# A change to a kernel

A Trainium2 kernel in raw Bass. Each change is traced through the code before it is run; then its result is given, and at the end why.

## The inputs

From the reference program:

~~~python
D_MODEL = 2048
BATCH = 1
SEQ = 256
DEPTH = 1
CHUNK = 64
MLSTM_HEADS = 8
MLSTM_WIDTH = D_MODEL
MLSTM_HEAD_DIM = MLSTM_WIDTH // MLSTM_HEADS
QK_CONV_WIDTH = 4
POOL_GROUPS = 4
POOL_WIDTH = D_MODEL // 2
POOL_GROUP_DIM = POOL_WIDTH // POOL_GROUPS
POOL_WINDOWS = (2, 4, 8, 16)
RMS_EPS = 1e-6
IN_SPLITS = (MLSTM_WIDTH, MLSTM_WIDTH, MLSTM_WIDTH, MLSTM_WIDTH, MLSTM_WIDTH,
             MLSTM_HEADS, MLSTM_HEADS, POOL_WIDTH, POOL_WIDTH, D_MODEL, D_MODEL)
IN_WIDTH = 5 * MLSTM_WIDTH + 2 * MLSTM_HEADS + 2 * POOL_WIDTH + 2 * D_MODEL
N_META = 16
D_MIX = D_MODEL
Q_BLOCK = 128
ROPE_THETA = 10000.0
A_HEADS = 8
A_QK_DIM = 64
A_V_DIM = 2 * A_QK_DIM
A_WIDTH = A_HEADS * A_V_DIM
B_HEADS = 8
B_Q_LORA = 512
B_KV_LORA = 256
B_NOPE = 128
B_ROPE = 64
B_V_DIM = 128
B_WIDTH = B_HEADS * B_V_DIM
A_Q_COLS = A_HEADS * 2 * A_QK_DIM
A_K_COLS = A_HEADS * 2 * A_QK_DIM
A_V_COLS = A_WIDTH
A_G_COLS = A_WIDTH
B_CQ_COLS = B_Q_LORA
B_CKV_COLS = B_KV_LORA
def setup_inputs(seed=0):
    out = dict(first_inputs(seed))
    for name, value in second_inputs(seed + 1).items():
        if name != "x":
            out[name + "_2"] = value
    return out
def setup_inputs(seed=0):
    import zlib
    import numpy as np
    out = dict(_drawn_inputs(seed))
    spreads = {}
    factors = {'mlstm_i_bias': 64.0,
     'qk_conv_b': 8.0,
     'mlstm_norm_w': 2.725,
     'attn_norm_w_2': 6.274,
     'diff_lambda_2': 2.871,
     'diff_subln_w_2': 32.357,
     'mla_q_norm_w_2': 8.0,
     'mla_kv_norm_w_2': 8.0,
     'final_norm_w_2': 8.195}
    for name, (base, spread) in spreads.items():
        noise = np.random.default_rng([zlib.crc32(name.encode()), seed]).standard_normal(out[name].shape)
        drawn = base * np.exp(spread * noise) if base else spread * noise
        out[name] = jnp.asarray(drawn.astype(out[name].dtype))
    for name, factor in factors.items():
        out[name] = (out[name] * factor).astype(out[name].dtype)
    return out
~~~

## The kernel

This version passes the check below. Parts that the changes do not touch are left out, as marked.

~~~python
import math
import numpy as np
import concourse.bass as bass
from concourse import mybir
F32 = mybir.dt.float32
F32R = mybir.dt.float32r
ACT = mybir.ActivationFunctionType
ALU = mybir.AluOpType
AX = mybir.AxisListType
P = 128
D = 2048
S = 256
META = 16
L2 = S + META
KC = D // P
TOK = S // P
H = 8
HD = D // H
VW = HD + 1
EPS = 1e-6
LAM0 = 0.8 - 0.6 * math.exp(-0.3 * 0)
MLA_SCALE = (128 + 64) ** -0.5
COLS = 512
SLOT_KC = 2
SLOT = SLOT_KC * COLS
RING = 4
LEAD = 3
GROUP = KC // SLOT_KC
STAGES = (
    ("QK", ("qk", "qk"), 4),
    ("V", ("v", "v"), 2),
    ("OZ", ("o", "z"), 4),
    ("UZ", ("u", "zb"), 2),
    ("MG", ("ga", "pa", "gb", "pb"), 4),
    ("WO", ("wo", "wo"), 2),
    ("CKQ", ("ckv", "cq"), 1),
    ("AK", ("ak", "ak"), 1),
    ("AV", ("av", "av"), 1),
    ("AQ", ("aq", "aq"), 1),
    ("UQ", ("uq", "uq", "ur"), 1),
    ("UKV", ("uk", "uk", "uv", "uv"), 1),
# ... lines 42 to 47 left out
def first_slots():
    at, out = 0, {}
    for name, kinds, times in STAGES:
        out[name] = at
# ... lines 52 to 57 stand in the diff
    return n // RING if isinstance(n, int) else (n - r) // RING
def align(n):
    return n + -n % 32
def packed(parts):
    at, out = 0, {}
    for name, n in parts:
        out[name] = (at, at + n)
        at += n
# ... lines 66 to 77 stand in the diff
    R_X, R_C, R_Y, R_Z, R_V, R_T = 49152, 83968, 116736, 149504, 165888, 182336
    KB4 = 4096
    def sb(name, shape, dt, offset):
        return nc.alloc_sbuf_tensor_at(name, shape, dt, offset=BASE + offset)
# ... lines 82 to 84 left out
    xh = sb("xh", [P, KC, S], F32R, R_X)
    xl = sb("xl", [P, KC, S], F32R, R_X + 16384)
# ... lines 87 to 89 left out
    xn = sb("xn", [P, TOK, D], F32, R_Y)
    xsq = sb("xsq", [P, TOK, D], F32, R_C)
# ... lines 92 to 97 left out
    dmat = sb("dmat", [P, 384], F32, R_Z + 3584)
    pt = sb("pt", [P, 384], F32, R_Z + 5120)
# ... lines 100 to 109 stand in the diff
    wa = sb("wa", [P, 4, META + S], F32, R_C + 4352)
    wb = sb("wb", [P, 4, META + S], F32, R_C + 8704)
# ... lines 112 to 116 left out
    T3 = T2 + align(4 * SMALL_W)
# ... lines 118 to 123 stand in the diff
    x2l = sb("x2l", [P, KC, L2], F32R, R_X + 17408)
# ... lines 125 to 127 left out
    metat = sb("metat", [P, KC, META], F32, R_V + 8192)
    aq = sb("aq", [P, H, S], F32, R_C)
    ak = sb("ak", [P, H, L2], F32, R_C + 8192)
# ... lines 131 to 138 left out
    ckvn = sb("ckvn", [P, 3, 384], F32, R_Z)
# ... lines 140 to 142 left out
    cqh = sb("cqh", [P, 4, S], F32R, R_V)
    cql = sb("cql", [P, 4, S], F32R, R_V + 4096)
# ... lines 145 to 154 left out
    pm = [sb(f"pm{b}", [P, KEYS], F32, W3 + 1664 * b) for b in range(2)]
# ... lines 156 to 161 left out
    ps = nc.alloc_psum_tensor("ps", [P, 8, 512], F32)
    def sm(name, a=0, n=None):
        lo, hi = SMALL[name]
        return small[:, lo + a:lo + a + (n or hi - lo - a)]
    def cn(name, a=0, n=None, p=P):
        lo, hi = CONST[name]
        return const[0:p, lo + a:lo + a + (n or hi - lo - a)]
    ident = cn("ident")
    def spread(ap, n):
        return ap.unsqueeze(2).to_broadcast([ap.shape[0], ap.shape[1], n])
    on = sb("on", [P, TOK, D], F32, R_Z)
    postw = sb("postw", [P, D], F32, R_X)
    xr = sb("xr", [P, TOK, D], F32, R_Y)
    sems = {}
    def sem(name):
        if name not in sems:
            sems[name] = ctx.enter_context(nc.semaphore(name))
        return sems[name]
# ... lines 180 to 183 left out
    psum_free = [sem("psum_free0"), sem("psum_free1")]
    def wait(eng, s, v):
        if not isinstance(v, int) or v > 0:
            eng.wait_ge(s, v)
    def group_numbers():
        at, outp = 0, {}
        for name, kinds, times in STAGES:
# ... lines 191 to 193 left out
    FIRST_G = group_numbers()
    def pe_group(pe, n, frees, out_at, moving, tiles, tokens, ring=0, kcs=KC, cols=COLS, before=None,
                 chunk=lambda kc: kc):
        hi, lo = moving
        for k in range(kcs // SLOT_KC):
# ... lines 199 to 208 stand in the diff
                kc = chunk(kc)
# ... lines 210 to 215 stand in the diff
                else:
                    two = tokens.stop - tokens.start <= S
# ... lines 218 to 223 stand in the diff
                                  skip_group_check=True)
                        last = pe.matmul(out_at(j), wl[r][:, c, f], hi[:, kc, tokens], start=False, stop=z,
                                         skip_group_check=True)
            last.then_inc(slots_done, 1)
    def half_bank(parity):
        return lambda j: ps[:, 2 * parity + j // 2, (j % 2) * S:(j % 2) * S + S]
    def whole_bank(first, width=COLS):
        return lambda m: ps[:, first + m, 0:width]
    def banks(parity):
        return ps[:, 2 * parity:2 * parity + 2, :].rearrange("p b (j s) -> p (b j) s", j=2)
# ... lines 234 to 241 stand in the diff
                                      sem("v_done"))
# ... lines 243 to 251 left out
    s_wosq, s_on, s_post, s_xr = sem("out_squares"), sem("out_scaled"), sem("post_w_in"), sem("x_again")
    s_t1, s_t2, s_x1, s_t3 = sem("tail_mean"), sem("tail_rstd"), sem("x1_done"), sem("tail")
    s_out = sem("stored")
    s_meta, s_mss, s_mms, s_mrs, s_mn, s_mt, s_mtc = (sem("meta_in"), sem("meta_squares"), sem("meta_mean"),
                                                      sem("meta_rstd"), sem("meta_normed"), sem("meta_turned"),
                                                      sem("meta_kept"))
    s_xkept, s_ss2, s_ms2, s_rs2, s_xs, s_xt2, s_xf2, s_xh2, s_xl2 = (
        sem("x1_kept"), sem("x1_squares"), sem("x1_mean"), sem("x1_rstd"), sem("x1_normed"), sem("x2_turned"),
        sem("x2_scaled"), sem("x2_high"), sem("x2_low"))
    s_ckc, s_cks, s_ckm, s_ckr, s_ckn, s_ckt, s_krs, s_krm, s_ckl, s_kpe = (
        sem("ckv_copied"), sem("ckv_squares"), sem("ckv_mean"), sem("ckv_rstd"), sem("ckv_normed"),
        sem("ckv_turned"), sem("kr_kept"), sem("kr_rotated"), sem("ckv_low"), sem("kpe_done"))
# ... lines 264 to 271 stand in the diff
        "queries", "scores_d", "scores_m", "max_d", "exp_d", "mix", "max_m", "exp_m", "turned_d", "kept_d",
        "sums_d", "squares", "mean", "rstd", "scale", "normed_d", "back_d", "out_d", "turned_m", "kept_m",
        "sums_m", "inverse_m", "normed_m", "back_m", "out_m")}
    s_og, s_oh, s_ol, s_fin, s_x1r, s_yn, s_ysq, s_t4, s_t5, s_t6 = (
        sem("out_gated"), sem("out_high"), sem("out_low"), sem("final_w_in"), sem("x1_back"), sem("y_summed"),
        sem("y_squares"), sem("y_mean"), sem("y_rstd"), sem("y_scaled"))
# ... lines 278 to 280 left out
    def _(sp):
        for m in range(TOK):
# ... lines 283 to 289 stand in the diff
        with sp.Fori(1, SLOTS // RING) as i:
            for r in range(RING):
                sp.wait_ge(split_done, i * RING + (r - RING + 1))
# ... lines 293 to 302 left out
        sp.wait_ge(s_xkept, 16)
        sp.wait_ge(s_out, 4 * 16)
    @block.tensor
# ... lines 306 to 321 stand in the diff
            off = 0
# ... lines 323 to 329 stand in the diff
                off += slots_of(kind)
        X, Y, Z = (xh, xl), (yh, yl), (zh, zl)
        def x_there(j, kind, k):
            pe.wait_ge(s_xl, (k * SLOT_KC + SLOT_KC - 1) // 4 + 1)
# ... lines 334 to 353 stand in the diff
            for m in range(TOK):
                last = turn(ps[:, 6, 16 * w + 8 * m:16 * w + 8 * m + 8], rows[:, row, m * P:(m + 1) * P], H)
# ... lines 356 to 416 left out
        uses = [FIRST_G["CKQ"] // 2, FIRST_G["CKQ"] // 2]
        X2 = (x2h, x2l)
        xtok = [slice(META, META + P), slice(META + P, L2)]
        pe.wait_ge(psum_free[0], uses[0])
# ... lines 421 to 445 stand in the diff
# ... lines 446 to 471 left out
        for stage in ("AK", "AV"):
            for j in range(2):
                pe_group(pe, FIRST[stage] + j * GROUP, both(), whole_bank(0, L2), X2, None, slice(0, L2),
# ... lines 475 to 486 stand in the diff
        n = FIRST["UKV"]
# ... lines 488 to 534 left out
        def quarter(p, k, odd):
# ... lines 536 to 557 left out
            if k == 3 and here:
# ... lines 559 to 562 left out
# ... lines 563 to 571 stand in the diff
        gate_group(3)
        for j in range(4):
            def out_there(k):
                if j == 0:
# ... lines 576 to 582 stand in the diff
        prev = None
        for name, kinds, times in STAGES:
# ... lines 585 to 617 left out
    def _(act):
        def drain():
            act.drain()
        def split(n, r):
            act.wait_ge(raw_in[r], 16 * slot_turn(n, r) + 16)
            wait(act, slots_done, n - RING + 1)
            act.activation(wh[r][:, :, :], raw[r][:, :, :], ACT.Copy).then_inc(wh_done, 1)
        act.sem_inc(s_htc, 1)
# ... lines 626 to 634 stand in the diff
        act.activation(wgh[:, :, :], wg[:, :, :], ACT.Copy).then_inc(s_wgh, 1)
        def evac(kind, k, i, j, done):
# ... lines 637 to 689 left out
            if kind == "wo" and k == 0:
# ... lines 691 to 693 left out
                for m in range(TOK):
                    last = act.activation(ps[:, 4 + m, :], ps[:, 2 * j + m, :], ACT.Square,
                                          accum_out=stat[:, 12 + 4 * m + q:13 + 4 * m + q])
                    drain()
                act.drain().then_inc(s_wosq, 1)
            if kind == "ckv" and k == 0:
                act.wait_ge(slots_done, done)
                act.activation(ckvn[:, 0:2, :], ps[:, 0:2, 0:384], ACT.Copy)
                act.activation(ckvn[:, 2, :], ps[:, 4, 0:384], ACT.Copy)
                act.drain().then_inc(psum_free[0], 1)
                for m in range(3):
                    act.activation(sqs[:, 0:S], ckvn[:, m, 0:S], ACT.Square, accum_out=stat[:, 30 + m:31 + m])
                    drain()
                act.drain().then_inc(s_cks, 1)
            if kind == "cq" and k == 0:
                act.wait_ge(slots_done, done)
                act.activation(cqn[:, :, :], ps[:, 2:4, :], ACT.Copy)
                act.drain().then_inc(psum_free[1], 1)
                for m in range(TOK):
                    act.activation(sqs[:, :], cqn[:, m, :], ACT.Square, accum_out=stat[:, 36 + m:37 + m])
                    drain()
                act.drain().then_inc(s_cqs, 1)
# ... lines 716 to 724 stand in the diff
                act.wait_ge(slots_done, done)
                to = aq if kind == "aq" else qn
                act.activation(to[:, 4 * j:4 * j + 4, :], banks(j), ACT.Copy).then_inc(psum_free[j], 1)
            if kind == "ur" and k == 0:
                act.wait_ge(slots_done, done)
                act.activation(work[1][:, :, :], banks(0), ACT.Copy)
                act.drain().then_inc(psum_free[0], 1)
                act.sem_inc(s_qpr, 1)
            if kind == "uv" and k == 0:
# ... lines 734 to 743 stand in the diff
                act.activation(work[0][:, :, :], gates[:, bass.ds(i * 4, 4), :], ACT.Sigmoid).then_inc(s_gs, 1)
            if kind == "w2" and k == 1:
                q = i * 2 + j
                act.wait_ge(s_yn, q + 1)
# ... lines 748 to 801 left out
        def attend(kind, k, i, j):
# ... lines 803 to 814 left out
            for turn, b in enumerate(OUT_ORDER):
                if isinstance(i, int) and (kind, k, i, j) == HIGH_AT[turn]:
                    act.wait_ge(s_og, turn + 1)
# ... lines 818 to 825 stand in the diff
                act.activation(rows[:, 1, :], rows[:, 1, :], ACT.Ln, bias=1.0).then_inc(s_gact, 1)
            if kind == "v" and i == 1 and j == 0 and k == 5:
                act.wait_ge(s_gB, 1)
                act.activation(rows[:, 2, :], rows[:, 2, :], ACT.Exp, scale=-1.0).then_inc(s_gthr, 1)
            if kind in ("o", "z"):
# ... lines 831 to 840 left out
                if k == 7:
                    act.wait_ge(s_ht, h + 1)
                    wait(act, s_y, i)
# ... lines 844 to 852 stand in the diff
                act.activation(x2h[:, 4 * b:4 * b + 4, META:L2], x2f[b % 2][:, :, :], ACT.Copy).then_inc(s_xh2, 1)
        run(act, split, evac, attend, {"CKQ": between})
    @block.vector
    def _(dve):
        tt, ts, stt = dve.tensor_tensor, dve.tensor_scalar, dve.scalar_tensor_tensor
        def drain():
            dve.drain()
        def split(n, r):
            dve.wait_ge(wh_done, n + 1)
            tt(wl[r][:, :, :], raw[r][:, :, :], wh[r][:, :, :].bitcast(F32), ALU.subtract).then_inc(split_done, 1)
        dve.wait_ge(s_ss, 1)
# ... lines 864 to 874 stand in the diff
            tt(xl[:, 4 * b:4 * b + 4, :], xf[b % 2][:, :, :], xh[:, 4 * b:4 * b + 4, :].bitcast(F32),
               ALU.subtract).then_inc(s_xl, 1)
        for b in range(4):
            dve.wait_ge(s_xt, b + 1)
            if b >= 2:
                dve.wait_ge(s_xl, b - 1)
            w = sm("norm_pre", 4 * b, 4)
            tt(xf[b % 2][:, :, :], ps[:, 2 * b:2 * b + 2, :].rearrange("p b (j s) -> p (b j) s", j=2), spread(w, S),
# ... lines 883 to 888 stand in the diff
        def split_high_low(hi, lo, src, s):
            dve.tensor_copy(hi, src)
            drain()
            tt(lo, src, hi.bitcast(F32), ALU.subtract).then_inc(s, 1)
        def evac(kind, k, i, j, done):
# ... lines 894 to 986 left out
# ... lines 987 to 992 stand in the diff
                   postw[:, c].unsqueeze(1).to_broadcast([P, TOK, COLS]), ALU.mult).then_inc(psum_free[j], 1)
            if kind == "ckv":
# ... lines 995 to 1025 left out
        def quarter(p, k, odd):
# ... lines 1027 to 1030 left out
            if k == 0:
# ... lines 1032 to 1035 left out
                if here:
# ... lines 1037 to 1041 left out
                    for t, (lo, w) in enumerate(segs):
# ... lines 1043 to 1056 stand in the diff
                    dve.reciprocal(stat[:, b + 12:b + 16], stat[:, b + 8:b + 12])
# ... lines 1058 to 1066 left out
                if first >= 1:
                    dve.wait_ge(pair["back_m"], p)
                    dve.tensor_copy(oall[:, bass.ds(p + H - 1, 1), :].rearrange("p o s -> p (o s)"),
                                    ps[:, 6, 0:S]).then_inc(pair["out_m"], 1)
# ... lines 1071 to 1076 stand in the diff
            if k == 3 and here:
                dve.wait_ge(pair["squares"], p + 1)
                ts(stat[:, b + 20:b + 22], stat[:, b + 18:b + 20], 1.0 / P, EPS, ALU.mult, ALU.add).then_inc(
                    pair["mean"], 1)
        def attend(kind, k, i, j):
# ... lines 1082 to 1134 left out
            if kind == "aq" and k == 5:
# ... lines 1136 to 1138 left out
                c = slice(j * COLS, (j + 1) * COLS)
# ... lines 1140 to 1146 stand in the diff
                   cn("sin", META, S).unsqueeze(1).to_broadcast(wide), ALU.mult)
                tt(qp[:, :, :], work[1][:, :, :], cn("cos", META, S).unsqueeze(1).to_broadcast(wide), ALU.mult)
                drain()
                tt(qp[:, :, :], qp[:, :, :], work[2][:, :, :], ALU.add).then_inc(s_qp, 1)
# ... lines 1151 to 1154 left out
            for turn, b in enumerate(OUT_ORDER):
                c = slice(4 * b, 4 * b + 4)
                if isinstance(i, int) and (kind, k, i, j) == HIGH_AT[turn]:
# ... lines 1158 to 1160 left out
                    dve.wait_ge(s_oh, turn + 1)
# ... lines 1162 to 1171 stand in the diff
                drain()
# ... lines 1173 to 1185 left out
            if kind in ("o", "z"):
# ... lines 1187 to 1211 left out
                if k == 6:
# ... lines 1213 to 1215 left out
                    for m in range(TOK):
# ... lines 1217 to 1240 stand in the diff
                   x2h[:, 4 * b:4 * b + 4, META:L2].bitcast(F32), ALU.subtract).then_inc(s_xl2, 1)
            for b in range(4):
                dve.wait_ge(s_xt2, b + 1)
# ... lines 1244 to 1260 left out
                op0=ALU.mult, op1=ALU.mult).then_inc(s_t6, 1)
# ... lines 1262 to 1269 stand in the diff
        def set_down(h):
            e = const[0:H, h:h + 1] if isinstance(h, int) else const[0:H, bass.ds(h, 1)]
            pool.tensor_tensor(mrow[:, :], rows[:, 0, :], e.to_broadcast([H, S]), ALU.mult).then_inc(s_kst, 1)
            pool.tensor_copy(kst[:, :, :], qk[:, bass.ds(h * 2 + KC, 2), :]).then_inc(s_kst, 1)
# ... lines 1274 to 1287 left out
        pool.wait_ge(slots_done, FIRST["WO"])
        pool.dma_start(postw[:, :], post_w).then_inc(s_post, 16)
# ... lines 1290 to 1304 stand in the diff
        pool.tensor_tensor(stat[:, 38:40], stat[:, 36:38], half, ALU.pow).then_inc(s_cqr, 1)
        def set_queries(p):
            pool.tensor_copy(qst[1][:, :], qn[:, bass.ds(p, 1), :].rearrange("p o s -> p (o s)")).then_inc(
                pair["queries"], 1)
            pool.drain()
# ... lines 1310 to 1317 left out
        def pair_rstd(p, odd):
            b = 64 + 40 * odd
# ... lines 1320 to 1326 stand in the diff
        set_queries(0)
# ... lines 1328 to 1348 left out
def small_array(v):
    a = np.zeros((P, SMALL_W), np.float32)
    def put(name, m):
        lo, hi = SMALL[name]
        a[:m.shape[0], lo:hi] = m
# ... lines 1354 to 1360 left out
    put("kvnorm", v["mla_kv_norm_w_2"].reshape(2, P).T)
# ... lines 1362 to 1368 stand in the diff
    def put(name, m):
        lo, hi = CONST[name]
        a[:m.shape[0], lo:hi] = m
# ... lines 1372 to 1385 left out
    put("slope", np.tile(slopes, (P, 1)))
    half = 32
    ang = (np.arange(L2, dtype=np.float32)[None, :]
           * (np.float32(10000.0) ** (-np.arange(half, dtype=np.float32) / half))[:, None]).astype(np.float32)
    put("cos", np.tile(np.cos(ang), (4, 1)))
    put("sin", np.tile(np.sin(ang), (4, 1)))
    r = np.zeros((P, P))
    for b in (0, 64):
        for f in range(half):
# ... lines 1395 to 1401 stand in the diff
        k, n = w.shape
        return w.reshape(k // (SLOT_KC * P), SLOT_KC, P, n // COLS, COLS).transpose(3, 0, 2, 1, 4)
    w_in, w2 = v["w_in"].reshape(D, -1), v["w_in_2"].reshape(D, -1)
# ... lines 1405 to 1408 left out
    wo = groups(v["w_out"].reshape(D, D))
    aq, ak, av, ag = (groups(w2[:, i * 1024:(i + 1) * 1024]) for i in range(4))
    cq, bg = groups(w2[:, 4096:4608]), groups(w2[:, 4928:5952])
    kr = w2[:, 4864:4928]
    ckv = groups(np.concatenate([w2[:, 4608:4864], kr, kr, np.zeros((D, 128), w2.dtype)], 1))
    uq = v["w_uq_2"].reshape(512, H, 192)
    uqn, uqr = groups(uq[:, :, :P].reshape(512, 1024)), groups(uq[:, :, P:].reshape(512, 512))
    ukv = v["w_ukv_2"].reshape(256, H, 2, P)
    uk, uv = groups(ukv[:, :, 0].reshape(256, 1024)), groups(ukv[:, :, 1].reshape(256, 1024))
    w2o = groups(v["w_out_2"].reshape(4, D // 4, D)[list(OUT_ORDER)].reshape(D, D))
    order = [*q, *k, *vv]
    for i in range(4):
        order += [o[i], z[i]]
    for i in range(2):
        order += [u[i], zb[i]]
    for i in range(4):
        order += [ga[i], pa[i], gb[i], pb[i]]
    order += [*wo, *ckv, *cq, *ak, *av, *aq, *uqn, *uqr, *uk, *uv, *ag, *bg, *w2o]
    return np.concatenate(order)
def kernel(**v):
    from contextlib import ExitStack
# ... lines 1430 to 1432 left out
    w_in = v["w_in"].reshape(D, -1)
    arrays = {
# ... lines 1435 to 1441 stand in the diff
        "post_w": np.tile(v["norm_post_w"].reshape(1, D), (P, 1)),
        "final_w": np.tile(v["final_norm_w_2"].reshape(1, D), (P, 1)),
# ... lines 1444 to 1452 left out
~~~

## The check

Each version is built for the chip and then run in the instruction-level simulator with its race detector on. The run must end, and the outputs must be finite and agree with the reference within bounds. A version can fail by a data race, a semaphore race, a deadlock, NaN or inf, wrong values, a read of memory that it has not written, or a refusal by the build. The simulator fills memory that was never written with NaN and refuses most reads of bytes that still belong to an earlier tile.

## Change 1, to the kernel above

~~~diff
--- before.py
+++ after.py
@@ -52,6 +52,7 @@
         at += times * sum(map(slots_of, kinds))
     return out, at
 FIRST, SLOTS = first_slots()
+GATE_W = 32 + H
 OUT_ORDER = (0, 2, 1, 3)
 HIGH_AT = (("g", 4, 3, 0), ("g", 5, 3, 0), ("w2", 2, 0, 0), ("w2", 3, 0, 0))
 def slot_turn(n, r):
@@ -66,12 +67,12 @@
     return out, at
 SMALL, SMALL_W = packed((
     ("norm_pre", 16), ("conv_w", 128), ("conv_b", 32), ("mnorm", 16), ("pscale", 8), ("attn_norm", 16),
-    ("qnorm", 4), ("kvnorm", 2), ("subln", 1), ("ibias", 1), ("fbias", 1), ("lambda", 256)))
+    ("qnorm", 4), ("kvnorm", 2), ("subln", 1), ("ibias", 1), ("fbias", 1), ("lambda", 256), ("half", 4)))
 K0 = 144
 KEYS = K0 + L2
 CONST, CONST_W = packed((
     ("ident", 128), ("ones", 128), ("dmask", 384), ("inv", 64), ("rel", KEYS), ("cmask", KEYS),
-    ("slope", 8), ("cos", L2), ("sin", L2), ("rot", 128), ("half", 4)))
+    ("slope", 8), ("cos", L2), ("sin", L2), ("rot", 128)))
 def build_program(nc, ctx, x, meta, w_stream, w_gates, pool_w, small_in, const_in, post_w, final_w, out):
     x1_dram = nc.dram_tensor("x1_kept", (P, TOK, D), F32, kind="Internal").ap()
     BASE = 16512
@@ -100,10 +101,9 @@
     hn = sb("hn", [P, TOK, HD], F32, R_Z + 6656)
     mrow = sb("mrow", [H, S], F32, R_Z + 8704)
     rows = sb("rows", [H, 6, S], F32, R_Z + 9728)
-    wg = sb("wg", [P, KC, 2 * H], F32, R_Z)
-    wgh = sb("wgh", [P, KC, 2 * H], F32R, R_Z + 1024)
-    wgl = sb("wgl", [P, KC, 2 * H], F32R, R_Z + 2048)
-    gsb = sb("gsb", [P, TOK, 2 * H], F32, R_Z + 3072)
+    wg = sb("wg", [P, KC, GATE_W], F32, R_Z)
+    wgh = sb("wgh", [P, KC, GATE_W], F32R, R_Z + 4 * KC * GATE_W)
+    wgl = sb("wgl", [P, KC, GATE_W], F32R, R_Z + 8 * KC * GATE_W)
     mh = sb("mh", [P, KC, S], F32R, R_C)
     ml = sb("ml", [P, KC, S], F32R, R_C + 16384)
     upad = sb("upad", [P, 4, META + S], F32, R_C)
@@ -118,6 +118,7 @@
     const = sb("const", [P, CONST_W], F32, T3)
     T4 = T3 + align(4 * CONST_W)
     cqn = sb("cqn", [P, TOK, COLS], F32, R_T)
+    diag = sb("diag", [P, TOK, P], F32, R_T + 2 * 4352)
     sqs = sb("sqs", [P, COLS], F32, R_T + 4352)
     stat = sb("stat", [P, 144], F32, T4)
     x2h = sb("x2h", [P, KC, L2], F32R, R_X)
@@ -199,10 +200,12 @@
             if before:
                 before(k)
             wait(pe, split_done, n + k + 1)
-            if k == 0:
-                for s, v in frees:
-                    wait(pe, s, v)
             r = (ring + k) % RING
+            def free(c, at):
+                if k == 0 and c == 0:
+                    for s, v, o in frees:
+                        if o == at:
+                            wait(pe, s, v)
             for c in range(SLOT_KC):
                 kc = k * SLOT_KC + c
                 a, z = kc == 0, kc == kcs - 1
@@ -210,6 +213,7 @@
                 if tiles:
                     for m, t in enumerate(tiles):
                         o = out_at(m)
+                        free(c, m)
                         pe.matmul(o, hi[:, kc, t], wh[r][:, c, 0:cols], start=a, stop=False)
                         pe.matmul(o, hi[:, kc, t], wl[r][:, c, 0:cols], start=False, stop=False)
                         last = pe.matmul(o, lo[:, kc, t], wh[r][:, c, 0:cols], start=False, stop=z)
@@ -218,6 +222,7 @@
                     for j in range(4):
                         f = slice(j * P, (j + 1) * P)
                         st = a and (j % 2 == 0 or not two)
+                        free(c, j)
                         pe.matmul(out_at(j), wh[r][:, c, f], hi[:, kc, tokens], start=st, stop=False,
                                   skip_group_check=True)
                         pe.matmul(out_at(j), wh[r][:, c, f], lo[:, kc, tokens], start=False, stop=False,
@@ -234,8 +239,7 @@
     s_x, s_small, s_const, s_wg = [sem("x_in0"), sem("x_in1")], sem("small_in"), sem("const_in"), sem("wg_in")
     s_ss, s_ms, s_rstd, s_xn = sem("x_squares"), sem("x_mean"), sem("x_rstd"), sem("x_normed")
     s_xt, s_xf, s_xh, s_xl = sem("x_turned"), sem("x_scaled"), sem("x_high"), sem("x_low")
-    s_wgh, s_wgl, s_gmm, s_gsb, s_grow = (sem("gate_w_high"), sem("gate_w_low"), sem("gate_sums"),
-                                          sem("gate_copied"), sem("gate_rows"))
+    s_wgh, s_wgl, s_gmm, s_grow = sem("gate_w_high"), sem("gate_w_low"), sem("gate_sums"), sem("gate_rows")
     s_gact, s_gB, s_gthr, s_gT, s_gcol = (sem("gate_log"), sem("gate_scanned"), sem("gate_bound"),
                                           sem("gate_turned"), sem("gate_columns"))
     s_acc, s_conv, s_sg, s_qk, s_v = (sem("conv_first"), sem("conv_done"), sem("conv_sigmoid"), sem("qk_done"),
@@ -264,8 +268,7 @@
     s_cqs, s_cqm, s_cqr, s_cqn, s_cqt, s_cql = (sem("cq_squares"), sem("cq_mean"), sem("cq_rstd"),
                                                 sem("cq_normed"), sem("cq_turned"), sem("cq_low"))
     s_avt, s_avm, s_avn = sem("av_kept"), sem("av_turned"), sem("av_done")
-    s_qpr, s_qpm, s_qp, s_k2, s_l1, s_l2, s_lam = (sem("qp_raw"), sem("qp_rotated"), sem("qp_done"),
-                                                   sem("second_kept"), sem("lambda_sums"), sem("lambda_exp"),
+    s_qpr, s_qpm, s_qp, s_l1, s_l2, s_lam = (sem("qp_raw"), sem("qp_rotated"), sem("qp_done"), sem("lambda_sums"), sem("lambda_exp"),
                                                    sem("lambda_done"))
     s_gsum, s_gs, s_gate = sem("gate_summed"), sem("gate_sigmoid"), sem("gate_done")
     pair = {name: sem("pair_" + name) for name in (
@@ -283,7 +286,7 @@
             sp.dma_start(xn[:, m, :], x[m * P:(m + 1) * P, :]).then_inc(s_x[m], 16)
             if m == 0:
                 sp.dma_start(small[:, :], small_in).then_inc(s_small, 16)
-                sp.dma_start(const[:, :], const_in).then_inc(s_const, 16)
+        sp.dma_start(const[:, :], const_in).then_inc(s_const, 16)
         for n in range(RING):
             sp.dma_start(raw[n][:, :, :], w_stream[n]).then_inc(raw_in[n], 16)
         sp.dma_start(wg[:, :, :], w_gates).then_inc(s_wg, 16)
@@ -306,16 +309,15 @@
     def _(pe):
         def turn(o, i, n=P):
             return pe.transpose(o, i, ident[0:n, 0:n])
-        wait(pe, s_const, 16)
-        for b in range(4):
-            for j in range(4):
-                for m in range(TOK):
-                    if b == 0 and j == 0:
-                        pe.wait_ge(s_xn, m + 1)
-                    f = (4 * b + j) * P
-                    last = turn(ps[:, 2 * b + j // 2, (j % 2) * S + m * P:(j % 2) * S + (m + 1) * P],
-                                xn[:, m, f:f + P])
-            last.then_inc(s_xt, 1)
+        def by_feature(rows_, made, s):
+            for m in range(TOK):
+                pe.wait_ge(made, m + 1)
+                for c in range(KC):
+                    last = pe.matmul(ps[:, c // 2, (c % 2) * S + m * P:(c % 2) * S + (m + 1) * P],
+                                     rows_[:, m, c * P:(c + 1) * P], diag[:, m, :], start=True, stop=True)
+                    if m == TOK - 1 and c % 4 == 3:
+                        last.then_inc(s, 1)
+        by_feature(xn, s_xn, s_xt)
         def groups(name, i, moving, token_kinds=(), before=None):
             kinds = dict((a, b) for a, b, _ in STAGES)[name]
             per = sum(map(slots_of, kinds))
@@ -323,7 +325,7 @@
             for j, kind in enumerate(kinds):
                 by_token = kind in token_kinds
                 pe_group(pe, FIRST[name] + i * per + off,
-                         [(psum_free[j % 2], FIRST_G[name] // 2 + i * (len(kinds) // 2) + j // 2)],
+                         [(psum_free[j % 2], FIRST_G[name] // 2 + i * (len(kinds) // 2) + j // 2, 0)],
                          whole_bank(2 * (j % 2)) if by_token else half_bank(j % 2), moving[kind],
                          [slice(m * P, (m + 1) * P) for m in range(TOK)] if by_token else None, slice(0, S),
                          kcs=slots_of(kind) * SLOT_KC, before=before and (lambda k, j=j, kind=kind: before(j, kind, k)))
@@ -334,20 +336,13 @@
         with pe.Fori(0, 4) as i:
             groups("QK", i, {"qk": X}, before=x_there)
         pe.wait_ge(s_wgl, 1)
-        for m in range(TOK):
-            t = slice(m * P, (m + 1) * P)
-            for kc in range(KC):
-                o = ps[:, 4, m * 16:m * 16 + 16]
-                pe.matmul(o, xh[:, kc, t], wgh[:, kc, :], start=kc == 0, stop=False)
-                pe.matmul(o, xh[:, kc, t], wgl[:, kc, :], start=False, stop=False)
-                last = pe.matmul(o, xl[:, kc, t], wgh[:, kc, :], start=False, stop=kc == KC - 1)
+        for kc in range(KC):
+            o = ps[0:GATE_W, 4, 0:S]
+            pe.matmul(o, wgh[:, kc, :], xh[:, kc, :], start=kc == 0, stop=False)
+            pe.matmul(o, wgl[:, kc, :], xh[:, kc, :], start=False, stop=False)
+            last = pe.matmul(o, wgh[:, kc, :], xl[:, kc, :], start=False, stop=kc == KC - 1)
         last.then_inc(s_gmm, 1)
         groups("V", 0, {"v": X}, token_kinds=("v",))
-        pe.wait_ge(s_gsb, 1)
-        for w in range(2):
-            for m in range(TOK):
-                last = turn(ps[0:H, 5, w * S + m * P:w * S + (m + 1) * P], gsb[:, m, w * H:(w + 1) * H])
-        last.then_inc(s_grow, 1)
         groups("V", 1, {"v": X}, token_kinds=("v",))
         pe.wait_ge(s_gthr, 1)
         for w, row in enumerate((4, 2)):
@@ -421,25 +416,19 @@
         pe.wait_ge(psum_free[1], uses[1])
         pe.wait_ge(s_mtc, 1)
         pe.wait_ge(s_wosq, 4)
-        for m in range(TOK):
-            pe.wait_ge(s_xs, m + 1)
-            for c in range(KC):
-                last = turn(ps[:, c // 2, (c % 2) * S + m * P:(c % 2) * S + (m + 1) * P], on[:, m, c * P:(c + 1) * P])
-                if m == TOK - 1 and c % 4 == 3:
-                    last.then_inc(s_xt2, 1)
+        by_feature(xr, s_xs, s_xt2)
         def x2_there(k):
             pe.wait_ge(s_xl2, (k * SLOT_KC + SLOT_KC - 1) // 4 + 1)
         def both():
-            return [(psum_free[0], uses[0]), (psum_free[1], uses[1])]
+            return [(psum_free[0], uses[0], 0), (psum_free[1], uses[1], 2)]
         def used(*parities):
             for parity in parities:
                 uses[parity] += 1
         n = FIRST["CKQ"]
-        pe.wait_ge(s_xl2, 4)
-        pe_group(pe, n, [(psum_free[0], uses[0])], lambda m: ps[:, (0, 1, 4)[m], 0:384], X2,
-                 [slice(0, P), slice(P, 2 * P), slice(L2 - P, L2)], None, cols=384)
+        pe_group(pe, n, [(psum_free[0], uses[0], 0)], lambda m: ps[:, (0, 1, 4)[m], 0:384], X2,
+                 [slice(0, P), slice(P, 2 * P), slice(L2 - P, L2)], None, cols=384, before=x2_there)
         used(0)
-        pe_group(pe, n + GROUP, [(psum_free[1], uses[1])], whole_bank(2), X2, xtok, None)
+        pe_group(pe, n + GROUP, [(psum_free[1], uses[1], 0)], whole_bank(2), X2, xtok, None)
         used(1)
         def second(stage, j, k):
             if stage == "AK" and j == 1 and k == 2:
@@ -475,12 +464,12 @@
                          before=lambda k: second(stage, j, k))
                 used(0, 1)
         for j in range(2):
-            pe_group(pe, FIRST["AQ"] + j * GROUP, [(psum_free[j], uses[j])], half_bank(j), X2, None,
+            pe_group(pe, FIRST["AQ"] + j * GROUP, [(psum_free[j], uses[j], 0)], half_bank(j), X2, None,
                      slice(META, L2), before=lambda k: second("AQ", j, k))
             used(j)
         n = FIRST["UQ"]
         for j in range(3):
-            pe_group(pe, n, [(psum_free[j % 2], uses[j % 2])], half_bank(j % 2), (cqh, cql), None, slice(0, S),
+            pe_group(pe, n, [(psum_free[j % 2], uses[j % 2], 0)], half_bank(j % 2), (cqh, cql), None, slice(0, S),
                      kcs=4, ring=n % RING)
             used(j % 2)
             n += 2
@@ -563,9 +552,11 @@
                 pe.wait_ge(pair["exp_m"], p + 1)
                 turned(pm[odd], pair["turned_m"])
         def gate_group(q):
-            pe_group(pe, FIRST["G"] + q * GROUP, [(s_gsum, q)] if not isinstance(q, int) or q else both(),
+            pe_group(pe, FIRST["G"] + q * GROUP, [(s_gsum, q, 0)] if not isinstance(q, int) or q else [],
                      half_bank(0), X2, None, slice(META, L2), ring=FIRST["G"] % RING,
                      before=lambda k: quarter(q * 2 + k // 4, k % 4, k // 4))
+        pe.wait_ge(psum_free[0], uses[0])
+        pe.wait_ge(psum_free[1], uses[1])
         gate_group(0)
         with pe.Fori(1, 3) as q:
             gate_group(q)
@@ -576,7 +567,7 @@
                     if k < 2:
                         quarter(H, k, 0)
                     pe.wait_ge(s_ol, k // 2 + 1)
-            pe_group(pe, FIRST["W2"] + j * GROUP, [(s_yn, j - 1)] if j >= 2 else [(s_gsum, 4)],
+            pe_group(pe, FIRST["W2"] + j * GROUP, [(s_yn, j - 1, 0)] if j >= 2 else [(s_gsum, 4, 0)],
                      whole_bank(2 * (j % 2)), (oh, ol), [slice(0, P), slice(P, S)], None,
                      ring=FIRST["W2"] % RING, before=out_there, chunk=lambda kc: OUT_ORDER[kc // 4] * 4 + kc % 4)
     def run(eng, split, evac, attend, breaks):
@@ -626,9 +617,9 @@
         for m in range(TOK):
             act.wait_ge(s_x[m], 16)
             act.activation(xsq[:, m, :], xn[:, m, :], ACT.Square, accum_out=stat[:, m:m + 1]).then_inc(s_ss, 1)
-        for n in range(LEAD):
-            split(n, n)
         for b in range(4):
+            if b < LEAD:
+                split(b, b)
             act.wait_ge(s_xf, b + 1)
             act.activation(xh[:, 4 * b:4 * b + 4, :], xf[b % 2][:, :, :], ACT.Copy).then_inc(s_xh, 1)
         act.wait_ge(s_wg, 16)
@@ -716,9 +707,9 @@
             if kind in ("ak", "av", "uk") and k == 0:
                 act.wait_ge(slots_done, done)
                 to = {"ak": ak, "av": avt, "uk": kn}[kind]
-                act.activation(to[:, 4 * j:4 * j + 4, :], ps[:, 0:4, 0:L2], ACT.Copy)
-                act.drain().then_inc(psum_free[0], 1)
-                act.sem_inc(psum_free[1], 1)
+                for b in range(2):
+                    act.activation(to[:, 4 * j + 2 * b:4 * j + 2 * b + 2, :], ps[:, 2 * b:2 * b + 2, 0:L2], ACT.Copy)
+                    act.drain().then_inc(psum_free[b], 1)
                 if kind == "av":
                     act.sem_inc(s_avt, 1)
             if kind in ("aq", "uq") and k == 0:
@@ -734,10 +725,9 @@
                 act.wait_ge(slots_done, done)
                 c = slice((j - 2) * COLS, (j - 1) * COLS)
                 act.activation(vbn[:, 0:2, c], ps[:, 0:2, :], ACT.Copy)
+                act.drain().then_inc(psum_free[0], 1)
                 act.activation(vbn[0:META, 2, c], ps[0:META, 2, :], ACT.Copy)
-                act.drain().then_inc(psum_free[0], 1)
-                act.sem_inc(psum_free[1], 1)
-                act.sem_inc(s_k2, 1)
+                act.drain().then_inc(psum_free[1], 1)
             if kind == "g" and k == 2:
                 act.wait_ge(s_gsum, i + 1)
                 wait(act, s_gate, i)
@@ -818,8 +808,8 @@
                     act.activation(oh[:, 4 * b:4 * b + 4, :], gates[:, 4 * b:4 * b + 4, :], ACT.Copy).then_inc(s_oh, 1)
             if kind == "v" and i == 1 and j == 0 and k == 2:
                 act.wait_ge(s_grow, 1)
-                act.activation(rows[:, 0, :], ps[0:H, 5, 0:S], ACT.Identity, bias=sm("ibias")[0:H, :])
-                act.activation(rows[:, 1, :], ps[0:H, 5, S:2 * S], ACT.Abs, bias=sm("fbias")[0:H, :])
+                act.activation(rows[:, 0, :], rows[:, 0, :], ACT.Identity, bias=sm("ibias")[0:H, :])
+                act.activation(rows[:, 1, :], rows[:, 5, :], ACT.Abs, bias=sm("fbias")[0:H, :])
                 drain()
                 act.activation(rows[:, 1, :], rows[:, 1, :], ACT.Exp, scale=-1.0)
                 drain()
@@ -844,9 +834,10 @@
                     act.activation(work[3][:, 2 * j:2 * j + 2, :],
                                    ps[:, 4, :].rearrange("p (a s) -> p a s", a=2), ACT.Copy).then_inc(s_htc, 1)
         def between():
-            for m in range(TOK):
-                act.wait_ge(s_x1, m + 1)
-                act.activation(xsq[:, 0, :], xr[:, m, :], ACT.Square, accum_out=stat[:, 26 + m:27 + m])
+            for c in range(4):
+                m, q = c // 2, slice(c % 2 * 1024, c % 2 * 1024 + 1024)
+                act.wait_ge(s_x1, c + 1)
+                act.activation(xsq[:, m, q], xr[:, m, q], ACT.Square, scale=D ** -0.5, accum_out=stat[:, 44 + c:45 + c])
                 act.drain().then_inc(s_ss2, 1)
             for b in range(4):
                 act.wait_ge(s_xf2, b + 1)
@@ -864,11 +855,10 @@
         for m in range(TOK):
             dve.wait_ge(s_ss, m + 1)
             ts(stat[:, m:m + 1], stat[:, m:m + 1], 1.0 / D, EPS, ALU.mult, ALU.add).then_inc(s_ms, 1)
+        dve.wait_ge(s_const, 16)
         for m in range(TOK):
             dve.wait_ge(s_rstd, m + 1)
-            ts(xn[:, m, :], xn[:, m, :], stat[:, 2 + m:3 + m], None, ALU.mult).then_inc(s_xn, 1)
-        for n in range(LEAD):
-            split(n, n)
+            ts(diag[:, m, :], ident, stat[:, 2 + m:3 + m], None, ALU.mult).then_inc(s_xn, 1)
         dve.wait_ge(s_small, 16)
         def x_low(b):
             dve.wait_ge(s_xh, b + 1)
@@ -883,6 +873,8 @@
                ALU.mult).then_inc(s_xf, 1)
             if b >= 1:
                 x_low(b - 1)
+            if b < LEAD:
+                split(b, b)
         x_low(3)
         dve.wait_ge(s_wgh, 1)
         tt(wgl[:, :, :], wg[:, :, :], wgh[:, :, :].bitcast(F32), ALU.subtract).then_inc(s_wgl, 1)
@@ -987,6 +979,10 @@
             if kind == "wo" and k == 1:
                 q = i * 2 + j
                 dve.wait_ge(s_wosq, q + 1)
+                if q == 3:
+                    dve.tensor_reduce(stat[:, 20:22], stat[:, 12:20].rearrange("p (m q) -> p m q", m=2), AX.X, ALU.add)
+                    drain()
+                    ts(stat[:, 20:22], stat[:, 20:22], 1.0 / D, EPS, ALU.mult, ALU.add).then_inc(s_t1, 1)
                 dve.wait_ge(s_post, 16)
                 c = slice(q * COLS, (q + 1) * COLS)
                 tt(on[:, :, c], ps[:, 2 * j:2 * j + 2, :],
@@ -1043,14 +1039,6 @@
                         dve.tensor_reduce(stat[:, b + 2 * t:b + 2 * t + 2], sbd[:, :, lo:lo + w], AX.X, ALU.max)
                     drain()
                     ts(stat[:, b + 4:b + 8], stat[:, b:b + 4], -0.125, None, ALU.mult).then_inc(pair["max_d"], 1)
-                    dve.wait_ge(pair["scores_m"], p + 1)
-                    tt(pm[odd][:, :], ps[:, 4, 0:KEYS], cn("cmask"), ALU.add)
-                    drain()
-                    for t, (lo, w) in enumerate(segs):
-                        dve.tensor_reduce(stat[:, b + 26 + t:b + 27 + t], pm[odd][:, lo:lo + w], AX.X, ALU.max)
-                    drain()
-                    ts(stat[:, b + 28:b + 30], stat[:, b + 26:b + 28], -MLA_SCALE, None, ALU.mult).then_inc(
-                        pair["max_m"], 1)
             if k == 1:
                 if here:
                     dve.wait_ge(pair["exp_d"], p + 1)
@@ -1071,6 +1059,15 @@
                     dve.wait_ge(pair["back_d"], p)
                     ts(oall[:, bass.ds(p - 1, 1), :].rearrange("p o s -> p (o s)"), ps[:, 7, 0:S], sm("subln"), 0.8,
                        ALU.mult, ALU.mult).then_inc(pair["out_d"], 1)
+                if here:
+                    dve.wait_ge(pair["scores_m"], p + 1)
+                    tt(pm[odd][:, :], ps[:, 4, 0:KEYS], cn("cmask"), ALU.add)
+                    drain()
+                    for t, (lo, w) in enumerate(segs):
+                        dve.tensor_reduce(stat[:, b + 26 + t:b + 27 + t], pm[odd][:, lo:lo + w], AX.X, ALU.max)
+                    drain()
+                    ts(stat[:, b + 28:b + 30], stat[:, b + 26:b + 28], -MLA_SCALE, None, ALU.mult).then_inc(
+                        pair["max_m"], 1)
             if k == 2 and here:
                 dve.wait_ge(pair["exp_m"], p + 1)
                 dve.reciprocal(stat[:, b + 32:b + 34], stat[:, b + 30:b + 32]).then_inc(pair["inverse_m"], 1)
@@ -1140,7 +1137,7 @@
                 dve.tensor_copy(avn[:, 0:2, c], ps[:, 4:6, :])
                 dve.tensor_copy(avn[0:META, 2, c], ps[0:META, 6, :])
                 dve.drain().then_inc(s_avn, 1)
-            if kind == "uv" and j == 2 and k == 0:
+            if kind == "uk" and j == 1 and k == 0:
                 dve.wait_ge(s_qpm, 1)
                 wide = [P, 4, S]
                 tt(work[2][:, :, :], ps[:, 4:6, :].rearrange("p b (j s) -> p (b j) s", j=2),
@@ -1162,10 +1159,13 @@
                     tt(ol[:, c, :], gates[:, c, :], oh[:, c, :].bitcast(F32), ALU.subtract).then_inc(s_ol, 1)
             if kind == "v" and i == 0 and j == 0 and k == 2:
                 dve.wait_ge(s_gmm, 1)
-                dve.tensor_copy(gsb[:, :, :], ps[:, 4, 0:32].rearrange("p (m g) -> p m g", m=2)).then_inc(s_gsb, 1)
+                dve.tensor_copy(rows[:, 0, :], ps[0:H, 4, 0:S])
+                dve.tensor_copy(rows[:, 5, :], ps[32:GATE_W, 4, 0:S])
+                dve.drain().then_inc(s_grow, 1)
             if kind == "v" and i == 1 and j == 0 and k == 3:
                 dve.wait_ge(s_gact, 1)
-                ts(rows[:, 2, :], ps[0:H, 5, S:2 * S], sm("fbias")[0:H, :], 0.0, ALU.add, ALU.min)
+                ts(rows[:, 2, :], rows[:, 5, :], sm("fbias")[0:H, :], 0.0, ALU.add, ALU.min)
+                drain()
                 dve.memset(rows[:, 5, :], 0.0)
                 drain()
                 tt(rows[:, 2, :], rows[:, 2, :], rows[:, 1, :], ALU.subtract)
@@ -1217,24 +1217,23 @@
                         ts(hn[:, m, :], ps[:, 6 + m, 0:HD], stat[:, 10 + m:11 + m], None, ALU.mult)
                     dve.drain().then_inc(s_hn, 1)
         def between():
+            dve.wait_ge(s_xr, 16)
+            dve.wait_ge(s_t2, 1)
             drain()
-            dve.wait_ge(s_wosq, 4)
-            dve.tensor_reduce(stat[:, 20:22], stat[:, 12:20].rearrange("p (m q) -> p m q", m=2), AX.X, ALU.add)
-            drain()
-            ts(stat[:, 20:22], stat[:, 20:22], 1.0 / D, EPS, ALU.mult, ALU.add).then_inc(s_t1, 1)
-            dve.wait_ge(s_t2, 1)
-            dve.wait_ge(s_xr, 16)
+            for c in range(4):
+                m, q = c // 2, slice(c % 2 * 1024, c % 2 * 1024 + 1024)
+                stt(out=xr[:, m, q], in0=on[:, m, q], scalar=stat[:, 22 + m:23 + m], in1=xr[:, m, q],
+                    op0=ALU.mult, op1=ALU.add).then_inc(s_x1, 1)
             for m in range(TOK):
-                stt(out=xr[:, m, :], in0=on[:, m, :], scalar=stat[:, 22 + m:23 + m], in1=xr[:, m, :],
-                    op0=ALU.mult, op1=ALU.add).then_inc(s_x1, 1)
-            dve.tensor_copy(x2h[:, :, 0:META], metat[:, :, :])
-            drain()
-            tt(x2l[:, :, 0:META], metat[:, :, :], x2h[:, :, 0:META].bitcast(F32), ALU.subtract)
-            for m in range(TOK):
-                dve.wait_ge(s_ss2, m + 1)
-                ts(stat[:, 26 + m:27 + m], stat[:, 26 + m:27 + m], 1.0 / D, EPS, ALU.mult, ALU.add).then_inc(s_ms2, 1)
+                dve.wait_ge(s_ss2, 2 * m + 2)
+                ts(stat[:, 26 + m:27 + m], stat[:, 44 + 2 * m:45 + 2 * m], stat[:, 45 + 2 * m:46 + 2 * m], EPS,
+                   ALU.add, ALU.add).then_inc(s_ms2, 1)
+                if m == 0:
+                    dve.tensor_copy(x2h[:, :, 0:META], metat[:, :, :])
+                    drain()
+                    tt(x2l[:, :, 0:META], metat[:, :, :], x2h[:, :, 0:META].bitcast(F32), ALU.subtract)
                 dve.wait_ge(s_rs2, m + 1)
-                ts(on[:, m, :], xr[:, m, :], stat[:, 28 + m:29 + m], None, ALU.mult).then_inc(s_xs, 1)
+                ts(diag[:, m, :], ident, stat[:, 28 + m:29 + m], None, ALU.mult).then_inc(s_xs, 1)
             def low(b):
                 dve.wait_ge(s_xh2, b + 1)
                 tt(x2l[:, 4 * b:4 * b + 4, META:L2], x2f[b % 2][:, :, :],
@@ -1262,8 +1261,8 @@
     @block.gpsimd
     def _(pool):
         pool.memset(vn[:, :, :].rearrange("p m (h d) -> p m h d", h=H)[:, :, :, HD:VW], 1.0).then_inc(s_one, 1)
-        half = cn("half", 0, 2)
-        pool.wait_ge(s_const, 16)
+        half = sm("half", 0, 2)
+        pool.wait_ge(s_small, 16)
         for m in range(TOK):
             pool.wait_ge(s_ms, m + 1)
             pool.tensor_tensor(stat[:, 2 + m:3 + m], stat[:, m:m + 1], half[:, 0:1], ALU.pow).then_inc(s_rstd, 1)
@@ -1290,15 +1289,15 @@
         pool.dma_start(xr[:, :, :], x.rearrange("(m p) d -> p m d", p=P)).then_inc(s_xr, 16)
         pool.dma_start(metan[:, :], meta).then_inc(s_meta, 16)
         pool.wait_ge(s_mms, 1)
-        pool.tensor_tensor(stat[0:META, 25:26], stat[0:META, 24:25], cn("half", 0, 1, META), ALU.pow).then_inc(s_mrs, 1)
+        pool.tensor_tensor(stat[0:META, 25:26], stat[0:META, 24:25], sm("half", 0, 1)[0:META, :], ALU.pow).then_inc(s_mrs, 1)
         pool.wait_ge(s_t1, 1)
         pool.tensor_tensor(stat[:, 22:24], stat[:, 20:22], half, ALU.pow).then_inc(s_t2, 1)
         for m in range(TOK):
             pool.wait_ge(s_ms2, m + 1)
             pool.tensor_tensor(stat[:, 28 + m:29 + m], stat[:, 26 + m:27 + m], half[:, 0:1], ALU.pow).then_inc(s_rs2, 1)
-        pool.wait_ge(s_x1, 2)
+        pool.wait_ge(s_x1, 4)
         pool.dma_start(x1_dram, xr[:, :, :]).then_inc(s_xkept, 16)
-        const3 = cn("half", 0, 3)
+        const3 = sm("half", 0, 3)
         pool.wait_ge(s_ckm, 1)
         pool.tensor_tensor(stat[:, 33:36], stat[:, 30:33], const3, ALU.pow).then_inc(s_ckr, 1)
         pool.wait_ge(s_cqm, 1)
@@ -1320,7 +1319,6 @@
             pool.wait_ge(pair["mean"], p + 1)
             pool.tensor_tensor(stat[:, b + 22:b + 24], stat[:, b + 20:b + 22], half, ALU.pow).then_inc(pair["rstd"], 1)
         pool.wait_ge(s_qp, 1)
-        pool.wait_ge(s_k2, 2)
         pool.memset(qhalf[0][64:P, :], 0.0)
         pool.memset(qhalf[1][0:64, :], 0.0)
         pool.drain()
@@ -1362,7 +1360,13 @@
     put("subln", v["diff_subln_w_2"].reshape(1, P).T)
     put("ibias", v["mlstm_i_bias"].reshape(1, H).T)
     put("fbias", v["mlstm_f_bias"].reshape(1, H).T)
+    put("half", np.full((P, 4), -0.5))
     put("lambda", np.tile(v["diff_lambda_2"].reshape(1, 256), (P, 1)))
+    return a
+def gates_array(w):
+    a = np.zeros((P, KC, GATE_W), np.float32)
+    w = w.reshape(KC, P, 2 * H).transpose(1, 0, 2)
+    a[:, :, 0:H], a[:, :, 32:GATE_W] = w[:, :, 0:H], w[:, :, H:]
     return a
 def const_array():
     a = np.zeros((P, CONST_W), np.float32)
@@ -1395,7 +1399,6 @@
             r[b + half + f, b + f] = -1.0
             r[b + f, b + half + f] = 1.0
     put("rot", r)
-    put("half", np.full((P, 4), -0.5))
     return a
 def stream_array(v):
     def groups(w):
@@ -1435,7 +1438,7 @@
         "x": v["x"].reshape(S, D),
         "meta": v["meta_tokens_2"],
         "w_stream": stream_array(v),
-        "w_gates": np.ascontiguousarray(w_in[:, 5 * D:5 * D + 2 * H].reshape(KC, P, 2 * H).transpose(1, 0, 2)),
+        "w_gates": gates_array(w_in[:, 5 * D:5 * D + 2 * H]),
         "pool_w": np.ascontiguousarray(v["pool_w"].reshape(4, 2, P, HD).transpose(2, 0, 1, 3).reshape(P, 8, HD)),
         "small": small_array(v),
         "const": const_array(),
~~~

### Trace

1. The diff, in order.
- `GATE_W = 40`. "half" moves from CONST to SMALL. wg/wgh/wgl widen and gsb goes.
- `diag` is added at R_T+8704.
- `pe_group` frees become triples, awaited per output tile.
- s_gsb and s_k2 go.
- The const DMA follows both x DMAs.
- PE: `by_feature` (matmul against diag) replaces the transposes, for xn and later xr.
- Gate sums become [40, 256] in bank 4. The gate transposes into bank 5 go.
- CKQ: `pe.wait_ge(s_xl2, 4)` becomes `before=x2_there`.
- gate_group(0)'s waits are hoisted.
- ACT: splits are interleaved, evacuations are split per pair of banks, gate rows come from SBUF, and the squares come in quarters.
- DVE: diag scaling, an earlier s_t1, a later max_m, `qp` moved to "uk", and rows filled directly.
- Pool: half, s_x1 up to 4, no s_k2.
- Host arrays follow.

2. Space. SMALL_W goes from 481 to 485. 1924 and 1940 bytes both align to 1952, and CONST shrinks. Each gate weight takes 16·40·4 = 2560 bytes, so the three end at R_Z+7680, below mrow at 8704 and rows at 9728. They do cover dmat, pt and part of hn. hn's printed write is in the "o"/"z" stage, and dmat's and pt's writers are left out. PE reads wgh/wgl before V.

3. First transposition. Is the data ready when PE reads xn without a DMA wait? PE waits s_xn ≥ m+1. That comes from DVE after s_rstd (Pool), s_ms (DVE), and s_ss (ACT, after s_x[m]). DVE also waits `s_const, 16` before reading ident, and Pool waits s_small before reading half. The product xnᵀ·diag is the scaled transpose. Every matmul has start=True and stop=True on disjoint columns, so clearing the bank's bits harms nothing.

4. Start-up splits. Can ACT and DVE block each other? ACT runs split 0, waits xf 1, writes xh 0, then runs split 1. DVE runs xf 0, split 0 (wh_done 1 is there), xf 1, low 0 (xh 1 is there), split 1. The middle and last trips repeat this, and b=3 has no split. No cycle forms.

5. Gates. Stationary wgh[:, kc, :] has 40 columns and moving xh has 256, so the output ps[0:40, 4, 0:256] fits one bank. start at kc=0 clears quadrants 0 and 1. DVE copies partitions 0..7 into row 0 and 32..39 into row 5, drains, then raises s_grow. ACT reads both rows after s_grow and raises s_gact at the Ln. DVE then reads row 5, drains, and clears row 5. The added drain closes the overwrite. `gates_array` puts i at 0..7 and f at 32..39, which agrees with the reads.

6. Per-tile frees. In AK, whole_bank(0) gives j=0 bank 0 and j=2 bank 2. both() awaits psum_free[0] at 0 and psum_free[1] at 2. ACT now releases banks 0-1 and 2-3 separately, in that order. The counts stay one per parity. The left-out UKV calls are not printed.

7. x1. DVE makes four quarters of xr, each raising s_x1. ACT squares quarter c with scale D^-0.5 into stat 44+c. At m=0 DVE waits s_ss2 ≥ 2, at m=1 ≥ 4, and adds the two halves plus EPS. Pool's store waits s_x1 ≥ 4. s_t1 is raised after s_wosq 4 (q=3), and s_t2 follows, so the order stays whole.

8. CKQ, where a wait was removed. by_feature writes chunk c to bank c//2. Block b (chunks 4b..4b+3) therefore lies in banks 2b and 2b+1, and block 2 is in banks 4 and 5. The old wait for s_xl2 ≥ 4 meant DVE had taken all four blocks out of PSUM. Now `x2_there(0)` waits (0·2+1)//4+1 = 1, k=1 also waits 1, and k=7 waits 4.

9. What does PE write at k=0, c=0? `lambda m: ps[:, (0, 1, 4)[m], 0:384]` with three tiles: m=0 writes bank 0, m=1 bank 1, m=2 bank 4. The first matmul of each has start=True and overwrites. Banks 0 and 1 were block 0, already taken when s_xl2 is 1. Bank 4 is block 2.

10. Has DVE taken block 2 when s_xl2 is 1? The loop `for b in range(4): dve.wait_ge(s_xt2, b + 1)` has a body partly left out, but the buffers fix the order. `low(b)` reads `x2f[b % 2]`, so block 2 goes into the same x2f buffer as block 0. DVE must finish low(0), which raises s_xl2 to 1, before it writes block 2 into x2f[0]. The read of banks 4 and 5 therefore comes after the increment that releases PE.

11. Does another wait hold PE back? The free triple is `(psum_free[0], uses[0], 0)`, and `pe.wait_ge(psum_free[0], uses[0])` was already met before the transposes with that same value. split_done for the first slot: the printed splits run LEAD = 3 slots ahead, so CKQ's first slots should be split before `between`. The run loop is left out, but x2_there can only gain anything if this holds. s_xt2 is raised by PE itself. Nothing printed orders the bank 4 write after DVE's read of block 2.

12. Consequence. After s_xl2 = 1 PE does six matmuls into banks 0 and 1 and then enters bank 4, while DVE still has low(0)'s successor, the scaling of block 2, to do. The Trainium skill's PSUM page says that a TensorE write and a VectorE access to one bank and quadrant at the same time raise a collision, and the hardware does not arbitrate. Even without overlap, PE overwrites x2 chunks 8 and 9 before they are read.

13. The second CKQ group uses banks 2 and 3 after k=7 has waited s_xl2 = 4, so it is sound. The QK stage uses the same per-chunk wait but writes only banks 0 and 1 during its first group, which is block 0. The fault is peculiar to bank 4.

14. Later places. gate_group(0) waits both frees before any quarter, which is stricter. max_m moves to k=1 behind scores_m; ACT's matching waits are left out. `qp` at "uk" j=1 waits s_qpm, whose PE increment is left out. Removing s_k2 takes away Pool's order after the uv evacuation before it clears qhalf, whose address is left out.

15. Weighing. The early hunks close by printed waits. The CKQ group enters bank 4 with only s_xl2 = 1 behind it, while DVE's read of banks 4 and 5 must follow that increment. The two accesses are unordered, so the forecast is a data race on PSUM bank 4, met before any wrong output is compared.

Verdict before the run: it fails with a data race (chance of passing: 5 in 100).

### Result

The version failed with a data race.

~~~text
PsumBankConflict: PSUM bank conflict (core 0): PE WRITE(ps) and the earlier DVE READ(ps) both use PSUM bank 4, partitions 0-31, and nothing orders them: the earlier instruction is DVE instruction #660 and engine PE is only synchronized with DVE instructions through #659.
Prior Instruction I-10266 : DVE TensorTensor wait:S[x2_low]>=1 out=[dt.float32@x2f0_102_set:[[1024, 128], [1, 1024]]] in=[dt.float32@ps_set+2048:[[4096, 128], [1, 1024]], dt.float32@small_94_set+208:[[485, 128], [1, 4], [0, 256]]] op=AluOpType.mult  update:S[x2_scaled]++1
Current Instruction I-3869 :  PE Matmult out=[dt.float32@ps_set+2048:[[4096, 128], [1, 384]]] in=[dt.float32r@wh0_53_set:[[1024, 128], [1, 384]], dt.float32r@x2h_100_set+144:[[4352, 128], [1, 128]]] start_tensor_calc=True stop_tensor_calc=False tile_size=(128, 128) tile_position=(0, 0) 
~~~

## Trying a fix

Steps 8 to 12 found it. PE's first `start` matmul into bank 4 (+2048) meets DVE #660, block 2's scaling, while PE is synchronized only through #659. Its tile must await #660's `x2_scaled` increment, the third; a per-tile entry keeps `x2_there` for banks 0 and 1.

~~~diff
--- before.py
+++ after.py
@@ -426,5 +426,5 @@
                 uses[parity] += 1
         n = FIRST["CKQ"]
-        pe_group(pe, n, [(psum_free[0], uses[0], 0)], lambda m: ps[:, (0, 1, 4)[m], 0:384], X2,
+        pe_group(pe, n, [(psum_free[0], uses[0], 0), (s_xf2, 3, 2)], lambda m: ps[:, (0, 1, 4)[m], 0:384], X2,
                  [slice(0, P), slice(P, 2 * P), slice(L2 - P, L2)], None, cols=384, before=x2_there)
         used(0)
~~~

`free(0, 2)` now waits for the third `s_xf2` increment before bank 4 is entered. That increment needs only `s_xt2` and `s_xl2` at 1, both reached without this group, so no cycle forms. Banks 0 and 1 stay covered by `s_xl2`, and banks 2 and 3 follow `s_xl2` at 4. What could still show is a fault after CKQ: the moved `qp`, the later `max_m` or the removed `s_k2` rest on left-out lines. Chance of passing: 77 in 100.

The patched version passed the check.

The run confirms that awaiting the third `s_xf2` increment before bank 4 cures the fault; the patched version was not run on a chip. The wait stands just before the first write of bank 4, and PE's later matmuls, those into banks 0 and 1 included, wait behind it in program order. "needs only `s_xt2` and `s_xl2` at 1" is false: block 2 waits for `s_xt2` at 3. The worries about `qp`, `max_m` and `s_k2` leaned on left-out lines; the pass settles them for the simulator alone.

## Why change 1 failed

The deciding rule is the message's: two engines must not access one bank and quadrant with nothing ordering them; the Trainium skill's PSUM page gives the hazard on the chip, access at once. Before the change, the wait for all four blocks protected these lines. A chip could be harmed, depending on timing: the page reports wrong data for colliding readers, and PE could overwrite block 2 before DVE reads it (not run).

The trace in hindsight. The forecast was right. Steps 8 to 10 decided it, and the message's wait on x2_low confirms step 10's reuse of x2f0. Step 12's "overwrites x2 chunks 8 and 9" is too wide: each chunk is 256 columns and the write covers 384, so chunk 8 and the first 128 columns of chunk 9. It is also too certain: the two accesses are unordered, so without overlap PE may overwrite them first, or DVE may read them first. Step 11 leaned on the left-out run loop for the slot splits; the message settles that no other wait orders the pair. Step 14's doubt over s_k2 rested on left-out lines; the patched version keeps that removal and passed the simulator, which settles nothing about the chip.

To carry over. When a wait for all blocks is replaced by a per-chunk wait before a matmul group, list every PSUM bank that the group's first k-step writes, and check that the weaker count, or another wait before the first write of that bank, covers the bank's last reader, not only the readiness of the operands.
